# A change to a kernel

A Trainium2 kernel in raw Bass. Each change is traced through the code before it is run; then its result is given, and at the end why.

## The inputs

From the reference program:

~~~python
D_MODEL = 2048
BATCH = 1
SEQ = 256
DEPTH = 1
CHUNK = 64
N_META = 16
LEFT_PAD = CHUNK - N_META
Q_BLOCK = 128
MLA_HEADS = 16
Q_LORA = 512
KV_LORA = 512
QK_NOPE = 128
QK_ROPE = 64
V_HEAD = 128
MLA_WIDTH = MLA_HEADS * V_HEAD
MLA_SCALE = (QK_NOPE + QK_ROPE) ** -0.5
RET_HEADS = 8
RET_DK = 256
RET_DV = 256
RET_WIDTH = RET_HEADS * RET_DV
ROPE_BASE = 10000.0
IN_SIZES = (Q_LORA, KV_LORA, QK_ROPE, RET_HEADS * RET_DK, RET_HEADS * RET_DK, RET_WIDTH, RET_WIDTH, D_MODEL, D_MODEL)
IN_WIDTH = sum(IN_SIZES)
N_GROUPS = 4
EXPERTS_PER_GROUP = 8
N_EXPERTS = N_GROUPS * EXPERTS_PER_GROUP
TOP_K = 2
D_FF_EXPERT = 512
MOE_BLOCK = 128
ALPHA = (2.0 * DEPTH) ** 0.25
BETA = (8.0 * DEPTH) ** -0.25
LN_EPS = 1e-5
kernel_name = 'hybrid_mla_retention_hmoe_deepnorm'
_drawn_inputs = setup_inputs
def setup_inputs(seed: int = 0) -> dict:
    key = jax.random.key(seed)
    ks = jax.random.split(key, 24)
    f32 = jnp.float32
    def nrm(k, shape, scale):
        return jax.random.normal(k, shape, f32) * scale
    return {
        'x': nrm(ks[0], (BATCH, SEQ, D_MODEL), 1.0),
        'meta': nrm(ks[1], (N_META, D_MODEL), 1.0),
        'ln_in_g': 1.0 + nrm(ks[2], (D_MODEL,), 0.02),
        'ln_in_b': nrm(ks[3], (D_MODEL,), 0.02),
        'w_in': nrm(ks[4], (DEPTH, D_MODEL, IN_WIDTH), D_MODEL ** -0.5),
        'w_uq': nrm(ks[5], (DEPTH, Q_LORA, MLA_HEADS * (QK_NOPE + QK_ROPE)), Q_LORA ** -0.5),
        'w_ukv': nrm(ks[6], (DEPTH, KV_LORA, MLA_HEADS * (QK_NOPE + V_HEAD)), KV_LORA ** -0.5),
        'cq_g': 1.0 + nrm(ks[7], (DEPTH, Q_LORA), 0.02),
        'ckv_g': 1.0 + nrm(ks[8], (DEPTH, KV_LORA), 0.02),
        'ret_gn_g': 1.0 + nrm(ks[9], (DEPTH, RET_WIDTH), 0.02),
        'w_pa': nrm(ks[10], (DEPTH, MLA_WIDTH, D_MODEL), BETA * MLA_WIDTH ** -0.5),
        'w_pb': nrm(ks[11], (DEPTH, RET_WIDTH, D_MODEL), BETA * RET_WIDTH ** -0.5),
        'w_out': nrm(ks[12], (DEPTH, D_MODEL, D_MODEL), BETA * D_MODEL ** -0.5),
        'ln1_g': 1.0 + nrm(ks[13], (DEPTH, D_MODEL), 0.02),
        'ln1_b': nrm(ks[14], (DEPTH, D_MODEL), 0.02),
        'w_group': nrm(ks[15], (DEPTH, D_MODEL, N_GROUPS), D_MODEL ** -0.5),
        'b_group': nrm(ks[16], (DEPTH, N_GROUPS), 0.01),
        'w_expert': nrm(ks[17], (DEPTH, D_MODEL, N_EXPERTS), D_MODEL ** -0.5),
        'b_expert': nrm(ks[18], (DEPTH, N_EXPERTS), 0.01),
        'w1': nrm(ks[19], (DEPTH, N_EXPERTS, D_MODEL, D_FF_EXPERT), D_MODEL ** -0.5),
        'w3': nrm(ks[20], (DEPTH, N_EXPERTS, D_MODEL, D_FF_EXPERT), D_MODEL ** -0.5),
        'w2': nrm(ks[21], (DEPTH, N_EXPERTS, D_FF_EXPERT, D_MODEL), BETA * D_FF_EXPERT ** -0.5),
        'ln2_g': 1.0 + nrm(ks[22], (DEPTH, D_MODEL), 0.02),
        'ln2_b': nrm(ks[23], (DEPTH, D_MODEL), 0.02),
    }
def setup_inputs(seed=0):
    import zlib
    import numpy as np
    out = dict(_drawn_inputs(seed))
    spreads = {}
    factors = {'w_uq': 2.671,
     'cq_g': 8.0,
     'ckv_g': 8.0,
     'ret_gn_g': 32.166,
     'b_expert': 16.603,
     'ln2_g': 22.495,
     'ln2_b': 22.981,
     'b_group': 40.806}
    for name, (base, spread) in spreads.items():
        noise = np.random.default_rng([zlib.crc32(name.encode()), seed]).standard_normal(out[name].shape)
        drawn = base * np.exp(spread * noise) if base else spread * noise
        out[name] = __import__('jax').numpy.asarray(drawn.astype(out[name].dtype))
    for name, factor in factors.items():
        out[name] = (out[name] * factor).astype(out[name].dtype)
    return out
~~~

## The kernel

This version passes the check below. Parts that the changes do not touch are left out, as marked.

~~~python
from contextlib import ExitStack
import concourse.bass as bass
from concourse import mybir
F32 = mybir.dt.float32
F32R = mybir.dt.float32r
I32 = mybir.dt.int32
U32 = mybir.dt.uint32
ALU = mybir.AluOpType
ACT = mybir.ActivationFunctionType
AXX = mybir.AxisListType.X
P = 128
D_MODEL = 2048
KD = D_MODEL // P
N_META = 16
SEQ = 256
TT = SEQ // P
# ... lines 17 to 33 left out
N_EXP = N_GROUPS * PER_GROUP
FF = 512
KF = FF // P
SLOTS = 64
# ... lines 38 to 46 left out
N_KV = N_KR + 1
N_Q = N_KV + MLA_PAIRS
# ... lines 49 to 54 left out
def need(eng, sem, value):
    if not isinstance(value, int) or value > 0:
        eng.wait_ge(sem, value)
class Chain:
    def __init__(self, eng, sem):
        self.eng, self.sem, self.count, self.shift = eng, sem, 0, 0
    def after(self, ins):
        ins.then_inc(self.sem, 1)
        self.count += 1
        self.eng.wait_ge(self.sem, self.count + self.shift)
# ... lines 65 to 69 left out
def moe_trunk(nc, ins, out):
# ... lines 71 to 73 left out
    def place(name, shape, at, dtype=F32):
        size = 4
        for s in shape[1:]:
            size *= s
        assert base + at + size <= end, (name, base + at + size, end)
        return nc.alloc_sbuf_tensor_at(name, shape, dtype, offset=base + at)
    def sem(name):
        return ctx.enter_context(nc.semaphore(name))
    with ctx:
# ... lines 83 to 91 left out
        mrg = place("mrg", [P, TT, D_MODEL], 165888)
# ... lines 93 to 135 left out
        K0 = 204800
        ident = place("ident", [P, P], K0)
# ... lines 138 to 163 left out
        ps = ctx.enter_context(nc.psum_tensor("ps", [P, 8, 512], F32))
# ... lines 165 to 235 left out
        def rows(w, u, c0, width=512):
            return w[512 * u:512 * (u + 1), bass.ds(c0, width)].rearrange("(k p) n -> p k n", p=P)
# ... lines 238 to 246 left out
        PAIRS = N_EXP // 2
        SCRATCH_ROWS = 2 * SEQ
        OUTSIDE = 4 * SCRATCH_ROWS
        RING_AT = (32768, 49152, 0, 16384, 114688, 163840)
# ... lines 251 to 253 left out
        xs = place("xs", [P, TT, KD, P], 98304)
# ... lines 255 to 260 left out
        wr = place("wr", [P, KD, N_GROUPS + N_EXP], 199680)
        g1t = place("g1t", [P, KD], 201984)
        b1t = place("b1t", [P, KD], 202048)
        lgt = place("lgt", [N_GROUPS + N_EXP, SEQ], 199680)
        gwr = place("gwr", [P, KD, N_GROUPS + N_EXP], 202112)
        wsum = place("wsum", [P, 2, N_GROUPS + N_EXP], 204416)
        wsumb = place("wsumb", [P, 2, N_GROUPS + N_EXP], K0 + 3968)
        lraw = place("lraw", [P, TT, N_GROUPS + N_EXP], K0 + 4256)
        negmu = place("negmu", [P, TT], K0 + 4576)
# ... lines 270 to 276 stand in the diff
        ab = place("ab", [P, 2, FF], M0)
        sg = place("sg", [P, 4 * SLOTS], M0 + 4096)
        hv = place("hv", [P, KF, SLOTS], M0 + 5120)
        zeros = place("zeros", [P, 4 * SLOTS], 182272)
        pg = place("pg", [P, TT, 2 * SLOTS], M0 + 5120 + 1024)
# ... lines 282 to 299 left out
        before = place("before", [P, P], K0 + 3072)
        fold = place("fold", [P, SLOTS], K0 + 3584)
        order = place("order", [P, N_EXP], K0 + 3840)
        brt = place("brt", [P, N_GROUPS + N_EXP], K0 + 7616)
        nxf = place("nxf", [1, 4], K0 + 5664)
        nxi = place("nxi", [1, 4], K0 + 5696, I32)
# ... lines 306 to 313 stand in the diff
        s_h1 = sem("s_h1")
        s_ws = sem("s_ws")
        s_wsp = sem("s_wsp")
        s_wsc = sem("s_wsc")
        s_co = sem("s_co")
# ... lines 319 to 324 stand in the diff
        s_r1 = sem("s_r1")
        s_r2 = sem("s_r2")
        s_asg = sem("s_asg")
# ... lines 328 to 338 left out
        s_hm = sem("s_hm")
# ... lines 340 to 342 left out
        s_hp = sem("s_hp")
        s_hxh = sem("s_hxh")
        s_hxl = sem("s_hxl")
        s_pg = sem("s_pg")
        s_gt = sem("s_gt")
        s_xg = sem("s_xg")
        s_xgl = sem("s_xgl")
# ... lines 350 to 357 left out
        s_stc = sem("s_stc")
        s_own = sem("s_own")
# ... lines 360 to 372 left out
        w1, w3, w2 = ins["w1"][0], ins["w3"][0], ins["w2"][0]
# ... lines 374 to 389 left out
        def done(eng, turn, x):
            eng.wait_ge(s_used2, 24 * turn + x + 1)
        def body(first):
            return [*range(4), *range(4, 20)] if first else [*range(-4, 20)]
        def step(x, first):
            return x if first and x < 4 else x + 4
# ... lines 396 to 402 stand in the diff
        def sync_experts(sp):
            def load(turn, x, to, src):
                n = unit_no(turn, x)
                if n is None or n >= RING2:
                    done(sp, turn, x + LOAD2 - 1 - RING2)
                elif n < 4:
                    sp.wait_ge(s_ob, 2 * RET_PAIRS + 1)
                elif n < 8:
                    sp.wait_ge(s_wused, N_UNITS)
# ... lines 412 to 434 stand in the diff
                else:
                    down(turn, 12, 2 * p)
                    up(turn, 16, w3, 2 * p + 1)
            def one_round(turn, rounds):
                pair(turn, 0, first=True)
                with sp.Fori(1, PAIRS - 1) as p:
                    pair(turn + p, p)
                pair(turn + PAIRS - 1, PAIRS - 1, last=True)
                down(turn + PAIRS - 1, 20, N_EXP - 1)
                sp.wait_ge(s_all, rounds)
                for t in range(TT):
                    for r in range(2):
                        if isinstance(turn, int):
# ... lines 448 to 455 stand in the diff
            with sp.If(more > 0):
                with sp.Fori(0, more) as r:
                    sp.wait_ge(s_yy, TT * (r + 1))
                    one_round(PAIRS * (r + 1), r + 2)
            sp.dma_start(ln2g[:, :], ins["ln2_g"].broadcast_to([P, D_MODEL])).then_inc(s_ln2, 16)
            sp.dma_start(ln2b[:, :], ins["ln2_b"].broadcast_to([P, D_MODEL])).then_inc(s_ln2b, 16)
# ... lines 462 to 467 left out
        def stage_constants(pool):
# ... lines 469 to 481 left out
            nc.gpsimd.iota(tokm[:, :], [[P, TT]], -OUTSIDE, 1,
                           allow_small_or_imprecise_dtypes=True).then_inc(s_tok, 1)
        def pool_experts(pool):
            def scatter(filled, par):
                pool.wait_ge(s_h1, TT)
                pool.wait_ge(s_ye[par], filled)
# ... lines 488 to 498 stand in the diff
                if not isinstance(rounds, int):
                    pool.wait_ge(s_used2, 24 * PAIRS * rounds - 4)
                nc.gpsimd.tensor_tensor(marks[:, 5:6], half[:, 0:1], half[:, 0:1], ALU.mult).then_inc(s_all, 1)
            pairs(1, PAIRS)
# ... lines 503 to 509 left out
        def scalar_experts(act):
            def hi(turn, x):
# ... lines 512 to 514 left out
                if isinstance(turn, int) and 24 * turn + x <= HELD:
                    act.wait_ge(s_wused, N_UNITS)
                else:
                    done(act, turn, x - HELD)
                nc.scalar.activation(wh2[:, x % HELD, :], raw_of(turn, x), ACT.Copy).then_inc(s_wh2, 1)
            def gathered(g, par, q, bank=None):
                act.wait_ge(s_gt, GQ * g + q + 1)
                nc.scalar.activation(xg[:, par, 4 * q:4 * q + 4, :, 0:SLOTS],
                                     ps[:, bank or 7 - q % 2, :].rearrange("p (k a s) -> p k a s", k=4, a=2),
                                     ACT.Copy).then_inc(s_xg, 1)
            def copy_up(turn, x, j, v):
                done(act, turn, x)
                need(act, s_hm, j)
                nc.scalar.activation(ab[:, v, :].rearrange("q (c p) -> q c p", c=KF),
                                     ps[:, v, :].rearrange("q (p c) -> q c p", c=KF),
                                     ACT.Copy).then_inc((s_ac, s_bc)[v], 1)
            def sigmoid(j):
                act.wait_ge(s_hm, j + 1)
                nc.scalar.activation(sg[:, :], ps[:, 6, 0:4 * SLOTS], ACT.Sigmoid).then_inc(s_sg, 1)
            def outputs(turn, x, j, par, before_):
# ... lines 535 to 537 left out
                nc.scalar.activation(yall[r, :].rearrange("p (b c) -> p b c", b=4), ps[r, 2:6, :],
                                     ACT.Copy, scale=wsc[r, par:par + 1]).then_inc(s_yc, 1)
            def last_outputs(turn):
                for c in range(2):
# ... lines 542 to 547 left out
                    nc.scalar.activation(yall[r, h].rearrange("p (b c) -> p b c", b=2), ps[r, b:b + 2, :],
                                         ACT.Copy, scale=wsc[r, 1:2]).then_inc((s_yh, s_yc)[c], 1)
            def pair(turn, par, first=False, early=None, last=False, rounds=None):
                for x in body(first):
# ... lines 552 to 572 left out
                    if k == (23 if last else 19):
                        outputs(turn, x, 2 * turn, 0, turn)
                    if k == 20 and last:
                        sigmoid(2 * turn + 1)
# ... lines 577 to 585 stand in the diff
            def one_round(turn, rounds, early=None):
                if not early:
                    for q in range(GQ):
# ... lines 589 to 593 left out
                with act.Fori(1, PAIRS // 2 - 1) as i:
# ... lines 595 to 605 left out
            for t in range(TT):
                act.wait_ge(s_h1, t + 1)
                nc.scalar.activation(xs[:, t, :, :], mrg[:, t, :].rearrange("q (p k) -> q k p", k=KD),
                                     ACT.Copy).then_inc(s_xs, 1)
# ... lines 610 to 625 left out
        def vector_experts(dve, own):
# ... lines 627 to 638 left out
            def stream(t):
                nc.vector.scalar_tensor_tensor(mrg[:, t, :], mrg[:, t, :], rstd[:, t:t + 1], ln1b[:, :], ALU.mult,
                                               ALU.add).then_inc(s_h1, 1)
            def gathered_rest(g, par, q, bank=None):
                dve.wait_ge(s_xg, GQ * g + q + 1)
                k = slice(4 * q, 4 * q + 4)
                nc.vector.tensor_tensor(xg[:, par, k, :, SLOTS:2 * SLOTS],
                                        ps[:, bank or 7 - q % 2, :].rearrange("p (k a s) -> p k a s", k=4, a=2),
                                        xg[:, par, k, :, 0:SLOTS].bitcast(F32), ALU.subtract).then_inc(s_xgl, 1)
# ... lines 648 to 684 left out
            own.after(nc.vector.scalar_tensor_tensor(r1[:, :, :], oh1[:, :, :], -4e30, r1[:, :, :], ALU.mult, ALU.add))
            first_max(r1[:, :, :], E, oh2[:, :, :], r2[:, :, :], rs[:, 8:10])
            routed.extend(range(begun + 1, own.count))
            nc.vector.tensor_tensor(asg[:, :, :], oh1[:, :, :], oh2[:, :, :], ALU.add).then_inc(s_asg, 1)
            dve.wait_ge(s_asg, 1)
            own.after(nc.vector.tensor_scalar(r1[:, :, :], asg[:, :, :], -1000.0, 1000.0, ALU.mult, ALU.add))
            dve.wait_ge(s_rank, 1)
            pr = ps[:, 6:8, 0:E]
# ... lines 693 to 704 stand in the diff
            nc.vector.tensor_reduce(rs[:, 18:19], r2[:, :, :].rearrange("p t e -> p (t e)"), AXX, ALU.max).then_inc(s_mxr, 1)
            lo(0, 2)
            for q in range(2, GQ):
# ... lines 708 to 719 left out
            def combine_weights():
# ... lines 721 to 732 left out
                own.after(nc.vector.tensor_tensor(rs[:, 16:18], ex[:, :, 0], ex[:, :, 1], ALU.add))
# ... lines 734 to 737 left out
                own.after(nc.vector.tensor_tensor(r2[:, :, :], oh2[:, :, :], ex[:, :, 1:2].broadcast_to([P, TT, E]), ALU.mult))
                own.after(nc.vector.tensor_tensor(wd[:, :, :, 0], wt[:, :, :], r2[:, :, :], ALU.add))
                dve.wait_ge(s_tok, 1)
# ... lines 741 to 747 stand in the diff
                ranks = rk_[:, :, bass.ds(2 * p, 2)].unsqueeze(3).broadcast_to([P, TT, 2, 2 * SLOTS])
                nc.vector.tensor_tensor(pd[:, :, :, :], slots, ranks, ALU.is_equal)
                nc.vector.tensor_copy(wdc[:, :, :, :], wd[:, :, bass.ds(2 * p, 2), :]).then_inc(s_pd, 1)
# ... lines 751 to 753 left out
            def product(j, par, before_):
# ... lines 755 to 763 left out
                nc.vector.tensor_tensor(hv[:, :, :], hv[:, :, :], b, ALU.mult).then_inc(s_hp, 1)
            def hidden_split(j, to=hx):
                dve.wait_ge(s_hp, j + 1)
# ... lines 767 to 770 left out
            def choices(t, rounds):
                for r in range(2):
                    dve.wait_ge(s_y[2 * t + r], 16 * rounds)
                nc.vector.tensor_tensor(acc[:, t, :], acc[:, t, :], yrow[:, t, 1, :], ALU.add).then_inc(s_yy, 1)
            def last_rest(turn, rounds):
                for c in range(2):
                    dve.wait_ge((s_yh, s_yc)[c], (rounds, 2 * turn + 2)[c])
# ... lines 778 to 782 left out
            def output_rest(j, par):
# ... lines 784 to 786 left out
                nc.vector.scalar_tensor_tensor(y, ps[r, 2:6, :], wsc[r, par:par + 1], y, ALU.mult,
                                               ALU.add).then_inc(s_ye[par], 1)
            def pair(turn, p, par, first=False, early=None, last=False):
                for x in body(first):
# ... lines 791 to 802 stand in the diff
                        early[k == 10]()
# ... lines 804 to 822 stand in the diff
                        lo(turn, x)
                pair(turn, 0, 0, first=True, early=early)
                if early:
                    dve.wait_ge(s_nx, 1)
                    more = dve.value_load(nxi[0:1, 0:1], min_val=0, max_val=ROUNDS - 1)
                with dve.Fori(0, PAIRS // 2 - 1) as i:
                    pair(turn + 1 + 2 * i, 1 + 2 * i, 1)
                    pair(turn + 2 + 2 * i, 2 + 2 * i, 0)
                pair(turn + PAIRS - 1, PAIRS - 1, 1, last=True)
# ... lines 832 to 836 left out
            with dve.If(more > 0):
                with dve.Fori(0, more) as r:
                    nc.vector.tensor_scalar_add(rk_[:, :, :], rk_[:, :, :], -float(SLOTS)).then_inc(s_next, 1)
# ... lines 840 to 847 left out
            def normal(t, c):
                h = slice(D_MODEL // 2 * c, D_MODEL // 2 * (c + 1))
                nc.vector.scalar_tensor_tensor(acc[:, t, h], acc[:, t, h], rstd[:, t:t + 1], ln2b[:, h], ALU.mult,
                                               ALU.add).then_inc(s_fin, 1)
# ... lines 852 to 855 left out
            nc.vector.scalar_tensor_tensor(acc[:, 0, 1536:], ps[:, FINAL_BANK[0][3], :], ALPHA, acc[:, 0, 1536:],
                                           ALU.mult, ALU.add).then_inc(s_acc, 1)
            dve.wait_ge(s_acc, 1)
            for c in range(4):
                collect(1, c)
                s = nc.vector.bn_stats(bst[:, 1, c, :], acc[:, 1, 512 * c:512 * (c + 1)])
                if c == 1:
                    dve.wait_ge(s_sum, 1)
                    nc.vector.tensor_scalar_mul(negmu[:, 0:1], mv[:, 0, 0:1], -1.0 / D_MODEL).then_inc(s_mean, 1)
# ... lines 865 to 869 left out
            nc.vector.tensor_scalar(var[:, 0:1], mv[:, 0, 1:2], 1.0 / D_MODEL, EPS, ALU.mult, ALU.add).then_inc(s_var, 1)
# ... lines 871 to 883 left out
        def tensor_experts(pe, turn_stream, logits):
# ... lines 885 to 893 left out
            for t in range(TT):
                m = nc.tensor.transpose(ps[:, 1, (N_GROUPS + N_EXP) * t:(N_GROUPS + N_EXP) * (t + 1)],
                                        lgt[:, P * t:P * (t + 1)], ident[0:N_GROUPS + N_EXP, 0:N_GROUPS + N_EXP])
# ... lines 897 to 900 left out
                keep_warm(1)
            pe.wait_ge(s_asg, 1)
            nc.tensor.matmul(ps[:, 6, 0:N_EXP], before[:, :], asg[:, 0, :], start=True, stop=True)
# ... lines 904 to 914 stand in the diff
                        m = nc.tensor.matmul(ps[:, bank, P * b:P * (b + 1)], xs[:, t, 4 * q + b, :], pg[:, t, :],
                                             start=t == 0, stop=t == 1, skip_group_check=True)
                m.then_inc(s_gt, 1)
            def unit(turn, x, pairs_, start, stop):
# ... lines 919 to 924 left out
                for i, (o, s, c) in enumerate(pairs_):
                    st, sp_ = (start and (i == 0 or not one)), (stop and (i == 3 or not one))
                    if raw:
                        m = nc.tensor.matmul(o, s.bitcast(F32), raw_of(turn, x)[:, c:c + 512], start=st, stop=sp_,
                                             skip_group_check=True)
                    else:
                        nc.tensor.matmul(o, s, wh2[:, x % HELD, c:c + 512], start=st, stop=False, skip_group_check=True)
                        m = nc.tensor.matmul(o, s, wl_of(turn, x)[:, c:c + 512], start=False, stop=sp_,
                                             skip_group_check=True)
                m.then_inc(s_used2, 1)
            def up(turn, x, u, v, par, a):
                o = ps[:, v, :]
# ... lines 937 to 943 stand in the diff
                for s, v in waits:
                    need(pe, s, v)
                for v in range(2):
                    for f in range(KF):
# ... lines 948 to 953 stand in the diff
                m.then_inc(s_hm, 1)
            def pair(turn, par, first=False, early=False, last=False, rounds=None):
                for x in body(first):
                    k = step(x, first)
                    j = 2 * turn
                    if early and k < 4:
                        pe.wait_ge(s_xgl, k + 1)
                    elif k == 0:
                        pe.wait_ge(s_xgl, GQ * turn + GQ)
                    if k == 0:
                        need(pe, s_ac, j)
                    if early and k == 8:
                        pe.wait_ge(s_mxr, 1)
                        nc.tensor.transpose(ps[0:1, 5, 0:P], rs[:, 18:19], ident[:, :]).then_inc(s_mxt, 1)
# ... lines 968 to 982 left out
                    if k < 4:
                        up(turn, x, u, 0, par, 0)
                    elif k < 8 or (20 <= k if last else 16 <= k < 20):
                        down(turn, x, u)
                    elif k < 12:
                        up(turn, x, u, 1, par, 0)
                    elif k < 16:
                        up(turn, x, u, 0, par, 1)
                    else:
# ... lines 992 to 1001 stand in the diff
                        pe.wait_ge(s_pd, turn + 1)
                        pe.wait_ge(s_hp, j)
                        for t in range(TT):
                            m = nc.tensor.transpose(ps[:, 7, P * t:P * (t + 1)],
                                                    pd[:, t, :, :].rearrange("p a s -> p (a s)")[:, SLOTS:3 * SLOTS],
                                                    ident[:, :])
# ... lines 1008 to 1014 stand in the diff
                                     start=True, stop=False, skip_group_check=True)
            def last_pair_back(t):
                for c in range(4):
                    nc.tensor.matmul(ps[:, FINAL_BANK[t][c], :], selt[:, P * t:P * (t + 1)], yall[:, 512 * c:512 * (c + 1)],
                                     start=False, stop=True, skip_group_check=True).then_inc(s_cmb, 1)
            def one_round(turn, rounds, early=False):
                if not early:
                    for q in range(GQ):
# ... lines 1023 to 1025 left out
                with pe.Fori(1, PAIRS // 2 - 1) as i:
                    pair(turn + 2 * i, 0)
                    pair(turn + 2 * i + 1, 1)
                pair(turn + PAIRS - 2, 0)
                pair(turn + PAIRS - 1, 1, last=True, rounds=rounds)
                last = turn + PAIRS - 1
                pe.wait_ge(s_hxl, 2 * last + 2)
                pe.wait_ge(s_hp, 2 * last + 2)
# ... lines 1034 to 1040 stand in the diff
                stream_back(1)
                last_pair_back(1)
            keep_warm(4, 0)
            pe.wait_ge(s_pg, 1)
            pe.wait_ge(s_xs, TT)
            for q in range(2):
                gather_blocks(q, FIRST_BANK[q])
# ... lines 1048 to 1060 left out
        def _(sp):
# ... lines 1062 to 1070 left out
            for c in range(2):
                sp.dma_start(unit_view(raw1, 0)[:, 2 * c:2 * c + 2, :],
                             rows(w_in, 0, C_CKV)[:, 2 * c:2 * c + 2, :]).then_inc((s_first, s_raw[0])[c], 16)
# ... lines 1074 to 1103 left out
            with sp.Fori(1, 4 + 1) as i:
# ... lines 1105 to 1107 left out
                sp.dma_start(yscr[bass.ds(P * i - P, P), :].rearrange("p (b c) -> p b c", c=4 * SLOTS),
                             zeros[:, :].unsqueeze(1).broadcast_to([P, KD // 2, 4 * SLOTS])).then_inc(s_zs, 16)
# ... lines 1110 to 1119 left out
        def _(act):
            def hi(n, turn=0):
# ... lines 1122 to 1125 left out
                nc.scalar.activation(wh[:, n % RING1, 0:c], raw1[:, n % RING1, 0:c], ACT.Copy).then_inc(s_wh, 1)
# ... lines 1127 to 1131 left out
            def latents(j, last):
                act.wait_ge(s_wused, last + 1)
# ... lines 1134 to 1141 left out
            def latent_hi(j, count):
                act.wait_ge(s_cn, KR * count)
                c = LAT_C0[j]
                nc.scalar.activation((cqh, ckh)[j][:, :, c:LT], csq[:, j, :, c:LT], ACT.Copy).then_inc(s_ch, 1)
            def key_copy(g):
                act.wait_ge(s_wused, N_KV + g + 1)
                b = 4 * (g % 2)
                nc.scalar.activation(kn[:, 2 * g:2 * g + 2, :], ps[:, b:b + 2, 0:LT], ACT.Copy).then_inc(s_kc, 1)
            def query_copy(g):
                act.wait_ge(s_wused, N_Q + g + 1)
                b = 2 * (g % 4)
                nc.scalar.activation(qro[:, 2 * g + 1, :], ps[:, b + 1, 0:SEQ], ACT.Copy).then_inc(s_qc, 1)
                nc.scalar.activation(qn[:, 2 * g:2 * g + 2, :], ps[:, b, :].rearrange("p (a q) -> p a q", a=2),
                                     ACT.Copy).then_inc(s_qc, 1)
# ... lines 1156 to 1163 left out
            def transposed(h):
# ... lines 1165 to 1167 left out
                nc.scalar.activation(ptm[0:2 * N_META, h % 2, :], ps[0:2 * N_META, 6 + h % 2, SEQ:2 * SEQ],
                                     ACT.Copy).then_inc(s_ptc, 1)
            def sigmoid_a(c):
                act.wait_ge(s_wused, N_GA + 4 * (c + 1))
                b = 2 * (c % 2)
                nc.scalar.activation(mrg[:, :, 512 * c:512 * (c + 1)], ps[:, b:b + 2, :], ACT.Sigmoid).then_inc(s_g, 1)
# ... lines 1174 to 1180 left out
            nc.scalar.activation(grow[:, :], ps[0:2 * KD, 7, 0:P], ACT.Copy).then_inc(s_gc0, 1)
            for c in range(2):
# ... lines 1183 to 1185 left out
                nc.scalar.activation(wh[:, 0, U // 2 * c:U // 2 * (c + 1)], raw1[:, 0, U // 2 * c:U // 2 * (c + 1)],
                                     ACT.Copy).then_inc((s_wh0, s_wh)[c], 1)
# ... lines 1188 to 1196 left out
            for n in range(N_GA):
# ... lines 1198 to 1203 left out
                if n == N_KV:
                    act.wait_ge(s_wused, N_KR + 1)
                    nc.scalar.activation(krt[:, :], ps[:, 4, 0:LT], ACT.Copy).then_inc(s_krc, 1)
# ... lines 1207 to 1233 left out
            def values(g, x):
                act.wait_ge(s_task, 10 * g + x + 1)
                if x < 2:
                    nc.scalar.activation(vn[:, x, :], ps[:, 6 + x, :], ACT.Copy).then_inc(s_vn, 1)
                else:
                    nc.scalar.activation(vnm[0:N_META, :], ps[0:N_META, 6, :], ACT.Copy).then_inc(s_vn, 1)
# ... lines 1240 to 1242 left out
            def retention(turn, first=False):
                for k in range(16):
                    hi(N_RET + k + 2, 4 * turn)
                    if k == 12:
                        act.wait_ge(s_wused, N_RET + 12 + 16 * turn)
                        act.wait_ge(s_rqr, turn + 1)
                        nc.scalar.activation(vt[:, :, :], ps[:, 2:6, 0:LT], ACT.Copy).then_inc(s_vt, 1)
# ... lines 1250 to 1269 left out
            for b in range(KD):
                act.wait_ge(s_mt, b + 1)
                nc.scalar.activation(oth[:, b, :], ps[:, b % 8, 0:SEQ], ACT.Copy).then_inc(s_mth, 1)
            def turned(j):
                act.wait_ge(s_yt, j + 1)
                act.wait_ge(s_rd, 4)
                nc.scalar.activation(yt[:, 4 * j:4 * j + 4, :],
                                     ps[:, 2 * j:2 * j + 2, :].rearrange("p b (k q) -> p (b k) q", k=2),
                                     ACT.Copy).then_inc(s_ytc, 1)
# ... lines 1279 to 1283 left out
            nc.scalar.activation(lgt[:, :], ps[0:N_GROUPS + N_EXP, 0, 0:SEQ], ACT.Copy).then_inc(s_lgc, 1)
            scalar_experts(act)
        @block.vector
        def _(dve):
# ... lines 1288 to 1332 left out
            def mean_square(j, count):
                dve.wait_ge(s_ss, count)
                c = LAT_C0[j]
                nc.vector.tensor_scalar(crs[:, j, c:LT], ps[:, SS_BANK[j], c:LT], 1.0 / RANK, EPS, ALU.mult,
                                        ALU.add).then_inc(s_sv, 1)
# ... lines 1338 to 1369 left out
            def rotary_queries(g):
# ... lines 1371 to 1375 left out
                nc.vector.tensor_tensor(dst, dst, raw, ALU.add).then_inc(s_qr, 1)
# ... lines 1377 to 1643 left out
        def _(pe):
# ... lines 1645 to 1709 left out
            for u in range(4):
                t_unit(N_CKV + u, 0, u, [(4 + b, 0, True) for b in range(4)], ready=4 * u,
                       turned=4 * u + 4 if u < 3 else None)
# ... lines 1713 to 1738 left out
            def values(g):
                n, bank = N_KV + g, 4 * (g % 2) + 2
# ... lines 1741 to 1744 left out
                for col, c, opens in ((0, X0, True), (2 * VH, X1, False)):
                    for k in range(4):
                        for j, (s, w) in enumerate(((ckh, w4[0]), (ckh, w4[1]), (ckl, w4[0]))):
                            nc.tensor.matmul(ps[:, bank, col:col + 2 * VH], s[:, k, c:c + P],
                                             w[:, k, :, NOPE:NOPE + VH],
                                             start=opens and k == 0 and j == 0, stop=k == 3 and j == 2,
                                             skip_group_check=True)
# ... lines 1752 to 1759 left out
            def queries(g):
                n, bank = N_Q + g, 2 * (g % 4)
# ... lines 1762 to 1768 left out
                for b, col, opens, part in ((0, 0, True, 0), (0, SEQ, False, 2), (1, 0, True, 1)):
                    for k in range(4):
                        c = 384 * k + P * part
                        for j, (w, s) in enumerate(((wh, cqh), (wh, cql), (wl, cqh))):
                            m = nc.tensor.matmul(ps[:, bank + b, col:col + SEQ], w[:, n % RING1, c:c + P], s[:, k, X0:LT],
                                                 start=opens and k == 0 and j == 0, stop=k == 3 and j == 2,
                                                 skip_group_check=True)
# ... lines 1776 to 1803 left out
            def weigh(h):
# ... lines 1805 to 1810 left out
                nc.tensor.matmul(o[:, P:SEQ], vx[:, 1, v], pt[:, h % 2, SEQ:3 * P], start=False, stop=True,
                                 skip_group_check=True).then_inc(s_pv, 1)
# ... lines 1813 to 1869 left out
            def ret_values(g, x):
                r, c0, bank = ((P, X0, 6), (P, X1, 7), (N_META, 0, 6))[x]
# ... lines 1872 to 1898 left out
            def retain(g, a):
                pe.wait_ge(s_std, 3 * g + 3)
                v = slice(DK * a, DK * (a + 1))
                for t in range(TT):
                    o = ps[:, 6 + a, DK * t:DK * (t + 1)]
                    nc.tensor.matmul(o, stm[:, a, P * t:P * (t + 1)], vnm[:, v], start=True, stop=False,
                                     skip_group_check=True)
                    m = nc.tensor.matmul(o, st[:, a, P * t:P * (t + 1)], vn[:, 0, v], start=False, stop=t == 0,
                                         skip_group_check=True)
                m = nc.tensor.matmul(o, st[:, a, 2 * P:3 * P], vn[:, 1, v], start=False, stop=True,
                                     skip_group_check=True)
# ... lines 1910 to 1976 left out
            for j in range(4):
                bank = 2 * j
# ... lines 1979 to 2057 left out
~~~

## The check

Each version is built for the chip and then run in the instruction-level simulator with its race detector on. The run must end, and the outputs must be finite and agree with the reference within bounds. A version can fail by a data race, a semaphore race, a deadlock, NaN or inf, wrong values, a read of memory that it has not written, or a refusal by the build. The simulator fills memory that was never written with NaN and refuses most reads of bytes that still belong to an earlier tile. The race detector takes semaphore waits and drains, with what follows from them, as order. Queue order serves between TensorE's matmuls and transposes, except in the row-tile case below; on another engine it does not order a compute instruction's write after an earlier compute instruction's read, whatever the distance. It also counts as data races, when nothing orders them, two engines on one PSUM bank and 32-partition quadrant, reads included; two matmuls from different row tiles of one tiling mode into one bank and quadrant; and two Pool instructions in which different Q7 cores both read or both write the same 16 partitions, the cores being counted from each operand's start partition. A wait on an engine's compute instruction covers its earlier compute instructions. Most reads of SBUF or PSUM bytes last written under another tensor's name are refused, padding included.

## Change 1, to the kernel above

~~~diff
--- before.py
+++ after.py
@@ -270,7 +270,8 @@
         yrow = place("yrow", [P, TT, 2, D_MODEL], RING_AT[0])
         acc = yrow[:, :, 0, :]
         selt = place("selt", [P, SEQ], 182272)
-        xn = place("xn", [P, TT, D_MODEL], 131072)
+        xn = place("xn", [P, TT, D_MODEL], RING_AT[3])
+        xrows = place("xrows", [P, KD, P], 98304)
         ln2g = place("ln2g", [P, D_MODEL], RING_AT[2])
         ln2b = place("ln2b", [P, D_MODEL], RING_AT[2] + 8192)
         M0 = 183296
@@ -306,8 +307,11 @@
         tokm = place("tokm", [P, TT], K0 + 5152)
         beyond = place("beyond", [P, 1], K0 + 5184)
         dest = place("dest", [P, 2], K0 + 5216, U32)
+        rowno = place("rowno", [P, 1], K0 + 5280, U32)
         wsc = place("wsc", [P, 2], K0 + 5248)
         gscr = nc.dram_tensor("gscr", (2, D_MODEL), F32).ap()
+        xscr = nc.dram_tensor("xscr", (SEQ, D_MODEL), F32).ap()
+        xnat = nc.dram_tensor("xnat", (SEQ, D_MODEL), F32).ap()
         yscr = nc.dram_tensor("yscr", (SCRATCH_ROWS, D_MODEL), F32).ap()
         s_c2 = sem("s_c2")
         s_tok = sem("s_tok")
@@ -319,6 +323,11 @@
         s_yt = sem("s_yt")
         s_ytc = sem("s_ytc")
         s_xs = sem("s_xs")
+        s_xst = sem("s_xst")
+        s_nat = sem("s_nat")
+        s_no = sem("s_no")
+        s_noc = sem("s_noc")
+        s_rows = sem("s_rows")
         s_lgt = sem("s_lgt")
         s_lgc = sem("s_lgc")
         s_lg = sem("s_lg")
@@ -396,7 +405,7 @@
         GQ = 4
         G_AT = (4, 8, 16, 20)
         FIRST_BANK = (7, 6, 5, 4)
-        G_FIRST = (8, 10, 16, 20)
+        G_FIRST = (16, 17, 19, 21)
         LAST_BANK = (0, 1, 6, 7)
         FINAL_BANK = ((2, 3, 4, 5), LAST_BANK)
         routed = []
@@ -412,23 +421,33 @@
                 elif n < 10:
                     sp.wait_ge(s_lgt, 1)
                 else:
-                    sp.wait_ge(s_xs, TT)
+                    sp.wait_ge(s_nat, 16 * TT)
                 sp.dma_start(to, src).then_inc(s_raw2[x % RING2 // LOAD2], 16)
-            def up(turn, x, w, e):
+            def up(turn, x, w, e, part=(0, 2)):
                 v = w[bass.ds(e, 1), :, :].rearrange("a (p k) n -> p (a k) n", p=P)
-                for u in (0, 2):
+                for u in part:
                     to = raw2[(x + u) % RING2 // 2]
                     load(turn, x + u, to[:, :, :].rearrange("p s (k n) -> p (s k) n", k=4), v[:, 4 * u:4 * u + 8, :])
             def down(turn, x, e):
                 v = w2[bass.ds(e, 1), :, :].rearrange("a (p c) n -> p (a c) n", p=P)
                 for c in (0, 2):
                     load(turn, x + c, raw2[(x + c) % RING2 // 2][:, :, :], v[:, c:c + 2, :])
+            def store_stream():
+                for t in range(TT):
+                    sp.wait_ge(s_xs, t + 1)
+                    sp.dma_start(xscr[P * t:P * (t + 1), :], xs[:, t, :, :].rearrange("q k p -> q (k p)")).then_inc(s_xst, 16)
+                    sp.dma_start(xnat[P * t:P * (t + 1), :], mrg[:, t, :]).then_inc(s_nat, 16)
             def pair(turn, p, first=False, last=False):
                 up(turn, 0 if first else -4, w1, 2 * p)
                 if not first:
                     down(turn, 0, 2 * p - 1)
                 up(turn, 4, w3, 2 * p)
-                up(turn, 8, w1, 2 * p + 1)
+                if first and isinstance(turn, int):
+                    up(turn, 8, w1, 2 * p + 1, (0,))
+                    store_stream()
+                    up(turn, 8, w1, 2 * p + 1, (2,))
+                else:
+                    up(turn, 8, w1, 2 * p + 1)
                 if last:
                     up(turn, 12, w3, 2 * p + 1)
                     down(turn, 16, 2 * p)
@@ -448,8 +467,10 @@
                             done(sp, turn + PAIRS - 1, 12 + 2 * t + r)
                         sp.dma_start(yrow[:, t, r, :],
                                      yscr[SEQ * r + P * t:SEQ * r + P * (t + 1), :]).then_inc(s_y[2 * t + r], 16)
-                if isinstance(turn, int):
-                    done(sp, turn + PAIRS - 1, 17)
+                for t in range(TT):
+                    if isinstance(turn, int):
+                        done(sp, turn + PAIRS - 1, 18 + t)
+                    sp.dma_start(xn[:, t, :], xnat[P * t:P * (t + 1), :]).then_inc(s_own, 16)
             one_round(0, 1)
             sp.wait_ge(s_nx, 1)
             more = sp.value_load(nxi[0:1, 0:1], min_val=0, max_val=ROUNDS - 1)
@@ -488,11 +509,21 @@
                 pool.indirect_dma_start(yscr[:, :], bass.IndirectOffsetOnAxis(dest[0:SLOTS, par:par + 1], 0),
                                         yall[own_rows(par), :], None, bounds_check=SCRATCH_ROWS - 1,
                                         oob_is_err=False).then_inc(s_scat[par], 16)
+            def rows(n):
+                if isinstance(n, int):
+                    pool.wait_ge(s_noc, n)
+                pool.wait_ge(s_gt, GQ * n)
+                pool.wait_ge(s_xst, 16 * TT)
+                pool.indirect_dma_start(xrows[:, :, :].rearrange("q k p -> q (k p)"), None, xscr[:, :],
+                                        bass.IndirectOffsetOnAxis(rowno[:, 0:1], 0), bounds_check=SEQ - 1,
+                                        oob_is_err=False).then_inc(s_rows, 16)
             def pairs(first, end):
                 with pool.Fori(first, end) as p:
                     scatter(p, 0)
+                    rows(p + 1)
                     scatter(p, 1)
             pool.wait_ge(s_zs, 16 * (SCRATCH_ROWS // P))
+            rows(1)
             def rows_there(rounds):
                 for par in range(2):
                     pool.wait_ge(s_scat[par], 16 * PAIRS * rounds - 16)
@@ -577,9 +608,6 @@
                     if k == 10 and last:
                         act.wait_ge(s_st, rounds)
                         nc.scalar.activation(selt[:, :], ps[:, 7, 0:SEQ], ACT.Copy, scale=1.0 / ALPHA).then_inc(s_stc, 1)
-                    if k in (1, 10) and last:
-                        nc.scalar.activation(xn[:, k % 2, :].rearrange("q (p k) -> q k p", k=KD),
-                                             xs[:, k % 2, :, :], ACT.Copy).then_inc(s_own, 1)
                     for q in range(GQ):
                         if k == (G_FIRST if first else G_AT)[q] and not last:
                             gathered(turn + 1, 1 - par, q)
@@ -693,12 +721,19 @@
             own.after(nc.vector.tensor_tensor(rk_[:, :, 0:E], pr, r1[:, :, :], ALU.add))
             own.after(nc.vector.tensor_scalar_add(rk_[:, :, E:E + 2], rk_[:, :, 0:2], -float(SLOTS)))
             def gather_matrix(g, col):
-                need(dve, s_gt, GQ * g)
+                if isinstance(g, int) and g == 1:
+                    dve.wait_ge(s_gt, GQ)
+                need(dve, s_no, g - 1)
                 slots = slots2[:, :].rearrange("p (a s) -> p a s", a=2).unsqueeze(1).broadcast_to([P, TT, 2, SLOTS])
                 ranks = rk_[:, :, bass.ds(col, 2)].unsqueeze(3).broadcast_to([P, TT, 2, SLOTS])
                 nc.vector.tensor_tensor(pg[:, :, :].rearrange("p t (a s) -> p t a s", a=2), slots, ranks,
                                         ALU.is_equal).then_inc(s_pg, 1)
+            def row_numbers(n, bank):
+                dve.wait_ge(s_no, n)
+                need(dve, s_rows, 16 * (n - 1))
+                nc.vector.tensor_tensor(rowno[:, 0:1], ps[:, bank, 2:3], beyond[:, :], ALU.add).then_inc(s_noc, 1)
             gather_matrix(0, 0)
+            own.after(nc.vector.memset(beyond[:, :], float(OUTSIDE)))
             own.after(nc.vector.scalar_tensor_tensor(r2[:, :, :], rk_[:, :, 0:E], 1.0, asg[:, :, :], ALU.add, ALU.mult))
             for q in range(2):
                 gathered_rest(0, 0, q, FIRST_BANK[q])
@@ -741,7 +776,6 @@
                 own.after(nc.vector.scalar_tensor_tensor(wd[:, :, :, 1], oh2[:, :, :], float(SEQ),
                                                          tokm[:, :].unsqueeze(2).broadcast_to([P, TT, E]),
                                                          ALU.mult, ALU.add))
-                own.after(nc.vector.memset(beyond[:, :], float(OUTSIDE)))
             def select(turn, p):
                 need(dve, s_hm, 2 * turn)
                 slots = slots2[:, :].unsqueeze(1).unsqueeze(1).broadcast_to([P, TT, 2, 2 * SLOTS])
@@ -791,12 +825,16 @@
                     k = step(x, first)
                     if k == (11 if first else 5):
                         select(turn, p)
-                    if k == 2 and first:
+                    if k == 1 and first:
                         gather_matrix(turn + 1, 2 * p + 2)
+                    if k == 8 and first:
+                        row_numbers(turn + 1, 3)
+                        gather_matrix(turn + 2, 2 * p + 4)
                     if k == 20 and last:
                         product(2 * turn + 1, 1, turn)
                         hidden_split(2 * turn + 1, hx2)
                     if k == 13 and early:
+                        row_numbers(turn + 2, 7)
                         hidden(2 * turn, 0, turn)
                     lo(turn, x + HELD)
                     if k in (3, 10) and early:
@@ -804,19 +842,20 @@
                     if k == 0 and not first:
                         hidden(2 * turn - 1, 1, turn - 1)
                     if k == 1 and not first and not last:
-                        gather_matrix(turn + 1, 2 * p + 2)
+                        gather_matrix(turn + 2, 2 * p + 4)
                     for q in range(GQ):
                         if k == (G_FIRST if first else G_AT)[q] and not last:
                             gathered_rest(turn + 1, 1 - par, q)
                     if k == 7 and not first:
                         output_rest(2 * turn - 1, 1)
                     if k == 12 and not early:
+                        if not last:
+                            row_numbers(turn + 2, 7)
                         hidden(2 * turn, 0, turn)
                     if k == (23 if last else 19):
                         output_rest(2 * turn, 0)
             def one_round(turn, rounds, early=None):
                 if not early:
-                    gather_matrix(turn, 0)
                     for q in range(GQ):
                         gathered_rest(turn, 0, q)
                     for x in range(HELD):
@@ -904,11 +943,19 @@
             nc.tensor.matmul(ps[:, 7, 0:N_EXP], ones[:, :], asg[:, 0, :], start=True, stop=False)
             nc.tensor.matmul(ps[:, 7, 0:N_EXP], before[:, :], asg[:, 1, :], start=False, stop=True).then_inc(s_rank, 1)
             def gather(g, q, *waits):
-                pe.wait_ge(s_pg, g + 1)
+                pe.wait_ge(s_rows, 16 * g)
                 for s, v in waits:
                     need(pe, s, v)
                 need(pe, s_xgl, GQ * g + max(q - 1, 0))
-                gather_blocks(q, 7 - q % 2)
+                for b in range(4):
+                    m = nc.tensor.transpose(ps[:, 7 - q % 2, P * b:P * (b + 1)], xrows[:, 4 * q + b, :], ident[:, :])
+                m.then_inc(s_gt, 1)
+            def number_rows(n, bank):
+                pe.wait_ge(s_pg, n + 1)
+                for t in range(TT):
+                    m = nc.tensor.matmul(ps[:, bank, 2:3], pg[:, t, :], tokm[:, t:t + 1], start=t == 0, stop=t == 1,
+                                         skip_group_check=True)
+                m.then_inc(s_no, 1)
             def gather_blocks(q, bank):
                 for b in range(4):
                     for t in range(TT):
@@ -937,7 +984,7 @@
                 unit(turn, x, [(o, xg[:, par, 4 * u + k, a, :], 512 * k) for k in range(4)], u == 0, u == 3)
             def down(turn, x, c, banks=(2, 3, 4, 5), of=hx):
                 unit(turn, x, [(ps[:, banks[nb], :], of[:, c, :], 512 * nb) for nb in range(4)], c == 0, c == 3)
-            def mix(turn, j, a, *waits):
+            def mix(turn, j, a, *waits, number=False):
                 pe.wait_ge(s_ac, j + 1)
                 pe.wait_ge(s_bc, j + 1)
                 pe.wait_ge(s_pd, turn + 1)
@@ -948,6 +995,8 @@
                         c = SLOTS * (4 * v + f)
                         nc.tensor.matmul(ps[:, 6, c:c + SLOTS], ab[:, v, P * f:P * (f + 1)], fold[:, :],
                                          start=True, stop=True, skip_group_check=True)
+                if number:
+                    number_rows(turn + 2, 7)
                 for t in range(TT):
                     m = nc.tensor.matmul(ps[:, 7, 0:2], pd[:, t, a, :], wdc[:, t, a, :], start=t == 0, stop=t == 1,
                                          skip_group_check=True)
@@ -992,10 +1041,14 @@
                         up(turn, x, u, 1, par, 1)
                     if early and k < 2:
                         gather_blocks(2 + k, FIRST_BANK[2 + k])
+                    if first and k == 3:
+                        pe.wait_ge(s_tok, 1)
+                        number_rows(turn + 1, 3)
                     if k == 0 and not first:
                         mix(turn - 1, j - 1, 1)
                     if k == (14 if early else 12):
-                        mix(turn, j, 0, *([(s_hp, j), (s_stc, rounds)] if last else [(s_xgl, GQ * (turn + 1) + 2)]))
+                        mix(turn, j, 0, *([(s_hp, j), (s_stc, rounds)] if last else
+                                          [(s_xgl, GQ * (turn + 1) + (0 if first else 2))]), number=not last)
                     if k == 20 and last:
                         mix(turn, j + 1, 1, (s_hp, j + 1))
                     if k == 8 and last:
@@ -1008,7 +1061,7 @@
                         m.then_inc(s_st, 1)
                     for q in range(GQ):
                         if k == (G_FIRST if first else G_AT)[q] and not last:
-                            gather(turn + 1, q, (s_hp, j if q < 2 else j + 1))
+                            gather(turn + 1, q, (s_hp, j if q < 2 and not first else j + 1))
             def stream_back(t):
                 for c in range(4):
                     nc.tensor.matmul(ps[:, FINAL_BANK[t][c], :], ident[:, :], xn[:, t, 512 * c:512 * (c + 1)],
@@ -1034,7 +1087,7 @@
                 for c in range(KF):
                     down(last, 20 + c, c, LAST_BANK, hx2)
                 pe.wait_ge(s_ye[0], last + 1)
-                pe.wait_ge(s_own, 2 * rounds)
+                pe.wait_ge(s_own, 16 * TT * rounds)
                 stream_back(0)
                 pe.wait_ge(s_ye[1], last + 1)
                 last_pair_back(0)
~~~

### Trace

1. Diff, in order.
 - `xn` moves to RING_AT[3] (16384). New `xrows` [P,16,128] takes 8192 bytes at 98304, the first half of `xs`.
 - New `rowno` (U32, K0+5280), DRAM `xscr` and `xnat`, and semaphores s_xst, s_nat, s_no, s_noc, s_rows.
 - G_FIRST becomes (16,17,19,21).
 - SP: the n=10 load waits s_nat 32. `store_stream` stores `xs` and `mrg`. `xn` is loaded by DMA, s_own by 16.
 - Pool: `rows(n)` gathers token rows from `xscr` into `xrows`.
 - ACT: the copies into `xn` are removed.
 - DVE: `gather_matrix` runs further ahead; `row_numbers` is new; the `beyond` memset moves up.
 - PE: `gather` transposes `xrows`; `number_rows` writes column 2 of bank 3 or 7, the latter inside `mix`; s_own target is 32*rounds.

2. Ring and stream. With first, `up(turn, 8, ..., (0,))` loads unit 8, then the stores are issued, then unit 10 is loaded. If unit_no gives 0..11 here, unit 10 goes to RING_AT[5] = 163840..180224, over `mrg` (165888..182272). It waits `s_nat, 16 * TT`, so `mrg` has been read out. Each store waits `s_xs, t + 1`, and ACT's copy waited s_h1, so both sources are ordered.

3. `xn` at 16384: 18%12//2 = 3, so units 18 and 19 last held this ring slot. `done(..., 18 + t)` precedes each 8192-byte half, and units 20..23 map to slots 4 and 5. PE waits s_own 32 for two DMAs of 16. In round 1 this holds. If a second round ran, reuse of slot 3 would need an order after `stream_back`; the lines around that are left out.

4. Index arithmetic. `tokm` is token-2048. A filled slot sums to token-2048, and `beyond` adds 2048, giving the token. An empty slot gives 2048, above `bounds_check=SEQ - 1`. The values are exact in fp32. `row_numbers` has one PSUM input and one SBUF input, which is legal.

5. Counts. pg matrices: 0, then 1 and 2 in turn 0, then turns 1..14 give 3..16 (column 32 at p=14 exists through `rk_[:, :, E:E + 2]`). `number_rows`: 1 at k=3, 2 in turn 0's mix, ..., 16 in turn 14's. `rows`: 1, then 2..16 for p=1..15. The sequences agree. From g = 2 on, overwriting pg waits `need(dve, s_no, g - 1)`; for g = 1 it waits `s_gt` 4.

6. Does `rows(p + 1)` read `rowno` unprotected, since a loop value skips the s_noc wait? It waits `s_gt, GQ * n`. Gather n-1 with q>=2 waits s_hp j+1 for turn n-2, and that increment comes from DVE's product, whose `hidden` call follows `row_numbers(n)`. So s_noc n is implied. Overwriting `rowno` waits s_rows 16*(n-1). `xrows` is overwritten only after all four quarters of gather n-1. No unordered pair here.

7. Progress. rows(1) needs s_noc 1 (DVE k=8), s_gt 4 (PE k=1) and s_xst 32; gather(1) sits at k=16. rows(2) follows scatter(1,0), after output 0 at k=19 of turn 0, and s_gt 8 at k=21; gather(2) is in turn 1 at k=4. No cycle appears in the printed waits.

8. Bank 3 in turn 0: PE writes `ps[:, 3, 2:3]` at k=3. DVE reads it at k=8 after s_no 1. PE next uses bank 3 in `down` at k=16, whose input `hx` comes from DVE's hidden split after k=13, so after the read. The hidden input's dependence orders this pair.

9. Bank 7 in the mix of turn 0 (PE k=14). After the fold matmuls into bank 6, `number_rows(2, 7)` issues two matmuls into `ps[:, 7, 2:3]`; the second carries s_no to 2. Immediately after, with no wait, come two matmuls into `ps[:, 7, 0:2]`, and only those raise `s_hm`.

10. DVE at k=13 runs `row_numbers(turn + 2, 7)`: `dve.wait_ge(s_no, 2)`, `need(dve, s_rows, 16)`, then the read of `ps[:, 7, 2:3]`. Could s_rows 16 place this read after the `0:2` matmuls? rows(1) needs only s_noc 1, s_gt 4 and s_xst, all independent of mix. Could an earlier DVE wait cover them? `select` at k=11 waits s_hm 0 in turn 0, and the mix itself waits s_pd from that select. The wait that implies s_hm 1 belongs to `hidden`, called after `row_numbers`.

11. Could PE instead be held until the read ends? Its next instructions are the `0:2` matmuls, and nothing between waits s_noc; in the whole diff only Pool waits on s_noc. The read and the two writes are therefore unordered: same bank, all four quadrants, two engines. Disjoint columns do not help. The Trainium skill's PSUM page states that TensorE writing while VectorE reads one bank and quadrant raises PSUM_COLLISION, at disjoint columns too. The pattern repeats in turns 1..14 at k=12.

12. A later question: empty slots. With 512 assignments over 32 experts of 64 slots, about three quarters of the slots are empty. Their out-of-range rows are skipped, so those partitions of `xrows` still hold bytes written as `xs` when `transpose(..., xrows[:, 4 * q + b, :], ...)` reads 128 partitions. That could be refused as another tensor's bytes, depending on how the simulator marks a skipped row. It is met at k=16, after the bank 7 conflict at k=14.

13. Weighing. The bank 7 pair is unordered on every schedule and comes first, in turn 0's mix. The stale `xrows` rows rank second. Forecast: the race detector should report DVE's `row_numbers` read of bank 7 against PE's weight matmuls into `ps[:, 7, 0:2]`.

Verdict before the run: it fails with a data race (chance of passing: 5 in 100).

### Result

The version failed with a data race.

~~~text
PsumBankConflict: PSUM bank conflict (core 0): DVE READ(ps) and the earlier PE WRITE(ps) both use PSUM bank 7, partitions 0-31, and nothing orders them: the earlier instruction is PE instruction #6478 and engine DVE is only synchronized with PE instructions through #6476.
Prior Instruction I-11553 :  PE Matmult out=[dt.float32@ps_set+3584:[[4096, 128], [1, 2]]] in=[dt.float32@wdc_164_set+4:[[8, 128], [1, 2]], dt.float32@pd_163_set+256:[[512, 128], [1, 128]]] start_tensor_calc=False stop_tensor_calc=True tile_size=(128, 128) tile_position=(0, 0)  update:S[s_hm]++1
Current Instruction I-4985 : DVE TensorTensor wait:S[s_rows]>=16 out=[dt.uint32@rowno_190_set:[[1, 128], [1, 1]]] in=[dt.float32@ps_set+3586:[[4096, 128], [1, 1]], dt.float32@beyond_188_set:[[1, 128], [1, 1]]] op=AluOpType.add  update:S[s_noc]++1
~~~

## Trying a fix

Steps 9 to 11 found it. `ps_set+3586` is column 2 of bank 7, read by DVE; `ps_set+3584` is PE's `0:2` product, #6478, which raises `s_hm`. The `s_no` wait reaches only #6476. The read must wait for that mix's `s_hm`, in early and later turns alike.

~~~diff
--- before.py
+++ after.py
@@ -731,4 +731,6 @@
             def row_numbers(n, bank):
                 dve.wait_ge(s_no, n)
+                if bank == 7:
+                    dve.wait_ge(s_hm, 2 * n - 3)
                 need(dve, s_rows, 16 * (n - 1))
                 nc.vector.tensor_tensor(rowno[:, 0:1], ps[:, bank, 2:3], beyond[:, :], ALU.add).then_inc(s_noc, 1)
~~~

With `n` equal to `turn + 2`, the count is `2 * turn + 1`, raised by the second weight product. The next bank 7 write, a gather, waits for `s_hp` from the product after this read. `hidden` needs the same mix at that place, so no new cycle appears. The main risk is step 12: empty slots leave rows of `xrows` last written as `xs`, and the transposes read them. That makes a pass less likely than not. Chance of passing: 42 in 100.

The patched version passed the check.

The run confirms that waiting for the mix's last matmul removes the conflict, and shows no second fault; the patched version was not run on a chip. It cures the fault and gives up only the early read beside the weight matmuls. The forecast's count is right. Its feared refusal of `xrows` did not come. That `hidden` waits for the same mix, and that it calls `product`, which raises `s_hp`, rests on left-out lines. For bank 7, the kept `s_no` wait is now redundant.

## Why change 1 failed

The deciding rule is the check's: two engines on one PSUM bank and quadrant need an order. The Trainium skill's PSUM page gives the same hazard, disjoint columns included. Before the change, `mix` wrote only `0:2` of bank 7, and its last matmul raised `s_hm`, so no earlier signal invited a read. On a chip an overlap raises `PSUM_COLLISION` and can return wrong row numbers (not run).

The trace in hindsight. The forecast of the change was right. Steps 9 to 11 decided it: the `s_no` increment precedes two further bank 7 matmuls, and neither `s_no` 2 nor `s_rows` 16 covers them.

Step 10's placing of the wait that implies `s_hm` inside `hidden` rested on left-out lines; the message agrees that no earlier DVE wait covered the weight matmuls. Step 8 also leaned on unprinted waits before `down`, and step 3 left later rounds open.

Step 12's doubt about skipped rows of `xrows` did not materialise: the patched version keeps the row gather and its transposes, and passed. How the simulator marks a skipped row is not shown by that.

To carry over. When a matmul group is added to a PSUM bank with its own semaphore, check whether later matmuls into the same bank and quadrant follow without waiting for the reader: the reader must then wait for the last of them, or they must wait for the reader, even if they write other columns.
